# A change to a kernel

A Trainium2 kernel in Tile for eight cores. Each change is traced through the code before it is run; then its result is given, and at the end why.

## The inputs

From the reference program:

~~~python
D_MODEL = 1024
BATCH = 1
SEQ = 1024
DEPTH = 1
D_MIX = D_MODEL
A_HEADS = 8
A_HEAD_DIM = 64
D_A = A_HEADS * A_HEAD_DIM
B_GROUPS = 8
B_GROUP_DIM = 64
D_B = B_GROUPS * B_GROUP_DIM
D_IN = 2 * D_A + D_B
CHUNK = 128
N_EXPERTS = 64
TOP_K = 8
N_EXPERT_GROUPS = 8
TOPK_GROUPS = 4
D_EXPERT = 256
D_SHARED = 256
ROUTED_SCALE = 2.5
EXPERT_BLOCK = 128
EPS = 1e-6
kernel_name = "hybrid_sgu_fnet_moe_encoder"
_drawn_inputs = setup_float32
def setup_float32(seed: int = 0) -> dict:
    key = jax.random.key(0)
    ks = jax.random.split(key, 22)
    f32 = jnp.float32
    L = DEPTH
    def nrm(k, shape, scale):
        return jax.random.normal(k, shape, f32) * scale
    return {
        "x": jax.random.normal(ks[0], (BATCH, SEQ, D_MODEL), f32),
        "norm1_g": 1.0 + nrm(ks[1], (L, D_MODEL), 0.01),
        "w_in": nrm(ks[2], (L, D_MODEL, D_IN), D_MODEL ** -0.5),
        "sgu_ln_g": 1.0 + nrm(ks[3], (L, D_A), 0.01),
        "sgu_ln_b": nrm(ks[4], (L, D_A), 0.02),
        "w_spatial": nrm(ks[5], (L, A_HEADS, CHUNK, CHUNK), CHUNK ** -0.5),
        "b_spatial": 1.0 + nrm(ks[6], (L, A_HEADS, CHUNK), 0.01),
        "out_norm_a_g": 1.0 + nrm(ks[7], (L, D_A), 0.01),
        "out_norm_b_g": 1.0 + nrm(ks[8], (L, D_B), 0.01),
        "w_out": nrm(ks[9], (L, D_MIX, D_MODEL), D_MIX ** -0.5),
        "norm2_g": 1.0 + nrm(ks[10], (L, D_MODEL), 0.01),
        "w_router": nrm(ks[11], (L, D_MODEL, N_EXPERTS), D_MODEL ** -0.5),
        "router_bias": nrm(ks[12], (L, N_EXPERTS), 0.01),
        "w_gate": nrm(ks[13], (L, N_EXPERTS, D_MODEL, D_EXPERT), D_MODEL ** -0.5),
        "w_up": nrm(ks[14], (L, N_EXPERTS, D_MODEL, D_EXPERT), D_MODEL ** -0.5),
        "w_down": nrm(ks[15], (L, N_EXPERTS, D_EXPERT, D_MODEL), D_EXPERT ** -0.5),
        "ws_gate": nrm(ks[16], (L, D_MODEL, D_SHARED), D_MODEL ** -0.5),
        "ws_up": nrm(ks[17], (L, D_MODEL, D_SHARED), D_MODEL ** -0.5),
        "ws_down": nrm(ks[18], (L, D_SHARED, D_MODEL), D_SHARED ** -0.5),
        "final_norm_g": 1.0 + nrm(ks[19], (D_MODEL,), 0.01),
    }
def setup_float32(seed=0):
    import zlib
    import numpy as np
    out = dict(_drawn_inputs(seed))
    spreads = {}
    factors = {}
    for name, (base, spread) in spreads.items():
        noise = np.random.default_rng([zlib.crc32(name.encode()), seed]).standard_normal(out[name].shape)
        drawn = base * np.exp(spread * noise) if base else spread * noise
        out[name] = __import__('jax').numpy.asarray(drawn.astype(out[name].dtype))
    for name, factor in factors.items():
        out[name] = (out[name] * factor).astype(out[name].dtype)
    return out
def setup_inputs():
    return {k: jnp.asarray(v).astype(jnp.bfloat16) for k, v in setup_float32(0).items()}
~~~

## The kernel

This version passes the check below.

~~~python
import ml_dtypes
import numpy as np
from concourse import bass, mybir
from concourse.libnrt import PhysicalAddress, get_dma_mask_from_physical, logical_to_physical_core_id
BF = mybir.dt.bfloat16
F16 = mybir.dt.float16
F32 = mybir.dt.float32
I32 = mybir.dt.int32
U32 = mybir.dt.uint32
OP = mybir.AluOpType
AF = mybir.ActivationFunctionType
AX = mybir.AxisListType
ALL = ("core_a", "core_b", "hbm")
G8 = [list(range(8))]
EPS = 1e-6
RT1024 = 1024 ** -0.5
RT512 = 512 ** -0.5
NB = 2
HC = 128
CAP = NB * HC
CC = HC // 16
def input_shard_spec():
    return {
        "x": (None, ALL, None),
        "w_gate": (None, ALL, None, None),
        "w_up": (None, ALL, None, None),
        "w_down": (None, ALL, None, None),
    }
def _tables():
    bf = ml_dtypes.bfloat16
    k = np.arange(1024)
    ang = 2 * np.pi * ((k[:, None] * k[None, :]) % 1024) / 1024.0
    C, S = np.cos(ang) / 16.0, np.sin(ang) / 16.0
    dft = np.zeros((8, 128, 8, 256), np.float32)
    for c in range(8):
        for t in range(8):
            dft[c, :, t, 0:128] = C[t * 128:(t + 1) * 128, c * 128:(c + 1) * 128]
            dft[c, :, t, 128:256] = S[t * 128:(t + 1) * 128, c * 128:(c + 1) * 128]
    d = np.arange(64)
    a64 = 2 * np.pi * ((d[:, None] * d[None, :]) % 64) / 64.0
    cd = np.kron(np.eye(2), np.cos(a64)) / 16.0
    sd = -np.kron(np.eye(2), np.sin(a64)) / 16.0
    i = np.arange(128)
    ident = np.eye(128)
    upper = (i[:, None] < i[None, :]).astype(np.float32)
    ones = np.ones((128, 128))
    rep = (i[:, None] % 16 == i[None, :] % 16).astype(np.float32)
    cst = np.concatenate([ident, cd, sd, upper, ones, rep], axis=1).astype(np.float16)
    sel = np.zeros((8, 512), np.float32)
    for h in range(8):
        sel[h, h * 64:(h + 1) * 64] = 1
    fc = np.zeros((128, 128), np.float32)
    fc[:, 0:16] = np.arange(16)[None, :]
    tri = (np.arange(8)[None, :] < np.arange(8)[:, None]).astype(np.float32)
    fc[:, 16:80] = tri.reshape(1, 64)
    fc[:, 80:88] = i[:, None] + 128 * np.arange(8)[None, :] + 1
    fc[:, 88:96] = (i[:, None] // 16 == np.arange(8)[None, :])
    fc[:, 96] = 1025 + i
    fc[:, 97] = 1153 + i
    fc[:, 98:114] = np.arange(16)[None, :] - 256
    return dft.astype(np.float16), cst, sel.astype(bf), fc
def kernel(tc, ins, outs):
    nc = tc.nc
    dft_np, cst_np, sel_np, fc_np = _tables()
    dft_d = nc.inline_tensor(dft_np, name="dft_tab")
    cst_d = nc.inline_tensor(cst_np, name="cst_tab")
    sel_d = nc.inline_tensor(sel_np, name="sel_tab")
    fc_d = nc.inline_tensor(fc_np, name="fc_tab")
    part = nc.dram_tensor("part", [1280, 1024], BF)
    dall = nc.dram_tensor("dall", [8, 128, 1024], BF)
    pid = nc.sync.partition_id()
    V, S, T, P, SY = nc.vector, nc.scalar, nc.tensor, nc.gpsimd, nc.sync
    with tc.sbuf_pool(name="sb", bufs=1) as sb, tc.sbuf_pool(name="rot", bufs=2) as rot, \
            tc.psum_pool(name="p1", bufs=4) as p1, tc.psum_pool(name="p2", bufs=2) as p2:
        def b1(shape, dtype=F32, name="b1"):
            return p1.tile(shape, dtype, tag="b1", name=name)
        def b2(shape, dtype=F32, name="b2"):
            return p2.tile(shape, dtype, tag="b2", name=name)
        def st(shape, dtype, name):
            return sb.tile(shape, dtype, name=name)
        ph1 = tc.sbuf_pool(name="ph1", bufs=1)
        ph1p = ph1.__enter__()
        def st1(shape, dtype, name):
            return ph1p.tile(shape, dtype, name=name)
        def expert_tiles(e, pool):
            res = []
            for lst, nm, src, shp in ((wg, "wg", "w_gate", [128, 8, 256]), (wu, "wu", "w_up", [128, 8, 256]),
                                      (wd, "wd", "w_down", [128, 2, 1024])):
                t = pool.tile(shp, BF, name="%s%d" % (nm, e))
                lst.append(t)
                res.append((t, src, e))
            return res
        def load_part(p, after=None):
            big(p[0][:], ins[p[1]][0, p[2]].rearrange("(k p) n -> p k n", p=128), after)
        def load_expert(e, pool, after=None):
            for p in expert_tiles(e, pool):
                load_part(p, after)
        e2w, scat, last_y = [], [], [None]
        paced, depth = [], [3]
        def big(out, in_, after=None):
            d = SY.dma_start(out=out, in_=in_)
            if after is not None:
                tc.add_manual_dep(d.ins, after.ins.name,
                                  mybir.DependencyInfo(mybir.DependencyClass.Sync, mybir.DependencyReason.DATA),
                                  reason="let the exchange go first")
            if len(paced) >= depth[0]:
                tc.add_manual_dep(d.ins, paced[-depth[0]].ins.name,
                                  mybir.DependencyInfo(mybir.DependencyClass.Sync, mybir.DependencyReason.DATA),
                                  reason="pace the loads")
            paced.append(d)
        x = st([128, 1024], BF, "x")
        SY.dma_start(out=x[:], in_=ins["x"][0])
        cst = st([128, 768], F16, "cst")
        S.dma_start(out=cst[:], in_=cst_d[:, :])
        vec = st1([24, 128], BF, "vec")
        S.dma_start(out=vec[0:8, :], in_=ins["norm1_g"][0].rearrange("(k p) -> k p", p=128))
        warm = st([128, 1], F32, "warm")
        V.memset(warm[:], 0.25)
        S.activation(warm[:], warm[:], AF.Gelu)
        zero = st([128, 1024], BF, "zero")
        V.memset(zero[:], 0.0)
        wtile = zero[:, 0:512]
        def warm_pe(n):
            pwm = b1([128, 512])
            for i in range(n):
                T.matmul(pwm[:], lhsT=wtile[:, 0:128], rhs=wtile, start=(i == 0), stop=(i == n - 1))
        warm_pe(11)
        win = st1([128, 8, 1536], BF, "win")
        win_v = ins["w_in"][0].rearrange("(k p) n -> p k n", p=128)
        def load_win(c0):
            for k0 in (0, 4):
                big(win[:, k0:k0 + 4, c0:c0 + 512], win_v[:, k0:k0 + 4, c0:c0 + 512])
        load_win(1024)
        SY.dma_start(out=vec[8:16, :], in_=ins["norm2_g"][0].rearrange("(k p) -> k p", p=128))
        SY.dma_start(out=vec[16:20, :], in_=ins["out_norm_a_g"][0].rearrange("(k p) -> k p", p=128))
        SY.dma_start(out=vec[20:24, :], in_=ins["out_norm_b_g"][0].rearrange("(k p) -> k p", p=128))
        load_win(512)
        g2t = st([128, 8], BF, "g2t")
        SY.dma_start(out=g2t[:], in_=ins["norm2_g"][0].rearrange("(p k) -> p k", k=8))
        rows = st1([1, 3072], BF, "rows")
        SY.dma_start(out=rows[:, 2048:2560], in_=ins["sgu_ln_g"][0:1, :])
        SY.dma_start(out=rows[:, 2560:3072], in_=ins["sgu_ln_b"][0:1, :])
        wsp = st1([128, 8, 128], BF, "wsp")
        SY.dma_start(out=wsp[:], in_=ins["w_spatial"][0].rearrange("h (a b) q -> (h a) b q", b=8))
        sel = st1([8, 512], BF, "sel")
        SY.dma_start(out=sel[:], in_=sel_d[:, :])
        bsp = st1([8, 128], BF, "bsp")
        SY.dma_start(out=bsp[:], in_=ins["b_spatial"][0])
        dft = st1([128, 8, 256], F16, "dft")
        big(dft[:], dft_d[bass.ds(pid, 1)].rearrange("o p t f -> (o p) t f"))
        wout = st1([128, 8, 1024], BF, "wout")
        wr = st([128, 8, 64], BF, "wr")
        rb = st([128, 64], BF, "rb")
        fc = st([128, 128], F32, "fc")
        wsgu = st([128, 8, 512], BF, "wsgu")
        wsd = st([128, 2, 1024], BF, "wsd")
        wg, wu, wd = [], [], []
        def load_shared(part_no, after):
            if part_no >= 2:
                f = part_no - 2
                big(wsd[:, f, :], ins["ws_down"][0, f * 128:(f + 1) * 128, :], after)
                return
            v = ins[("ws_gate", "ws_up")[part_no]][0].rearrange("(p k) n -> p k n", k=8)
            for k0 in (0, 4):
                big(wsgu[:, k0:k0 + 4, part_no * 256:part_no * 256 + 256], v[:, k0:k0 + 4, :], after)
        def load_rest(after):
            for k0 in (0, 4):
                big(win[:, k0:k0 + 4, 0:512], win_v[:, k0:k0 + 4, 0:512], after)
            SY.dma_start(out=rows[:, 0:1024], in_=ins["norm2_g"][0:1, :])
            SY.dma_start(out=rows[:, 1024:2048], in_=ins["final_norm_g"][:].unsqueeze(0))
            wout_v = ins["w_out"][0].rearrange("(k p) n -> p k n", p=128)
            for k0 in (0, 2, 4, 6):
                big(wout[:, k0:k0 + 2, :], wout_v[:, k0:k0 + 2, :])
            SY.dma_start(out=wr[:], in_=ins["w_router"][0].rearrange("(p k) n -> p k n", k=8))
            SY.dma_start(out=rb[:], in_=ins["router_bias"][0].partition_broadcast(128))
            SY.dma_start(out=fc[:], in_=fc_d[:, :])
            for e in range(2):
                load_expert(e, sb)
            e2w.extend(expert_tiles(2, sb))
            load_part(e2w[0])
        gub = [[st([128, CAP], F32, "gu%d%d" % (i, j)) for j in range(2)] for i in range(2)]
        for i in range(2):
            for j in range(2):
                P.memset(gub[i][j][:], 0.0)
        ident = cst[:, 0:128]
        cdm, sdm = cst[:, 128:256], cst[:, 256:384]
        upper, ones, repm = cst[:, 384:512], cst[:, 512:640], cst[:, 640:768]
        identf = st([128, 128], F32, "identf")
        P.tensor_copy(identf[:], ident)
        wrf = st([128, 8, 64], F32, "wrf")
        identb = st([128, 128], BF, "identb")
        V.tensor_copy(identb[:], ident)
        mhalf_t = st([128, 1], F32, "mhalf")
        P.memset(mhalf_t[:], -0.5)
        mhalf = mhalf_t[:]
        def rstd_of(mean_sq, name, other=EPS):
            r = st([128, 1], F32, name)
            V.tensor_scalar(r[:], mean_sq, other, None, OP.add)
            P.tensor_tensor(r[:], r[:], mhalf, OP.pow)
            return r
        junk = st([128, 1024], BF, "junk")
        ss1 = st([128, 1], F32, "ss1")
        S.activation(junk[:], x[:], AF.Square, scale=RT1024, accum_out=ss1[:])
        r1 = rstd_of(ss1[:], "r1")
        xs = st1([128, 1024], F16, "xs")
        S.activation(xs[:, 0:512], x[:, 0:512], AF.Copy, scale=r1[:])
        V.tensor_scalar(xs[:, 512:1024], x[:, 512:1024], r1[:], None, OP.mult)
        pv = b1([128, 8], BF)
        T.transpose(pv[:], vec[0:8, :], identb[0:8, 0:8])
        gcol = st([128, 24], F32, "gcol")
        g1t = st([128, 8], F32, "g1t")
        V.tensor_copy(g1t[:], pv[:])
        g1c, g2c, gac, gbc = g1t[:], g2t[:], gcol[:, 16:20], gcol[:, 20:24]
        px = b1([128, 8, 128], F16)
        for k in range(8):
            T.transpose(px[:, k, :], xs[:, k * 128:(k + 1) * 128], ident)
        xT = st1([128, 8, 128], F16, "xT")
        for k0 in (0, 4):
            V.tensor_tensor(xT[:, k0:k0 + 4, :], px[:, k0:k0 + 4, :],
                            g1c[:, k0:k0 + 4].unsqueeze(2).to_broadcast([128, 4, 128]), OP.mult)
        def proj(c0):
            ps = b1([128, 512])
            for k in range(8):
                T.matmul(ps[:], lhsT=xT[:, k, :], rhs=win[:, k, c0:c0 + 512], start=(k == 0), stop=(k == 7))
            return ps
        pz = proj(1024)
        zb = st1([128, 512], F16, "zb")
        S.copy(zb[:, 0:256], pz[:, 0:256])
        zcopy = V.tensor_copy(zb[:, 256:512], pz[:, 256:512])
        load_rest(zcopy)
        zall = st1([128, 8, 512], F16, "zall")
        with tc.collective(replica_groups=G8, shared_outs=[zall[:]], sems=1) as cc:
            (rs,) = cc.sems
            n = cc.remote_dma_broadcast_einops(zall[:], zb[:], remote_sem=rs, repeat="R p f -> S p R f")
            cc.wait_inc(rs, n, acquire=[zall[:]])
        g2r = st([128, 1024], BF, "g2r")
        fg = st([128, 512], BF, "fg")
        lng = st1([128, 512], BF, "lng")
        lnb = st1([128, 512], BF, "lnb")
        oner = st1([1, 128], BF, "oner")
        V.memset(oner[:], 1.0)
        def row_bcast(i):
            dst = (lng[:], lnb[:], g2r[:, 0:512], g2r[:, 512:1024], fg[0:64, :], fg[64:128, :])[i]
            c0 = (2048, 2560, 0, 512, 1024, 1536)[i]
            pr0 = b1([128, 512])
            T.matmul(pr0[:], lhsT=oner[:], rhs=rows[:, c0:c0 + 512], start=True, stop=True)
            S.copy(dst, pr0[:] if i < 4 else pr0[(i - 4) * 64:(i - 3) * 64, :])
        row_bcast(0)
        row_bcast(1)
        pvv = proj(512)
        v = st1([128, 512], F32, "v")
        S.activation(v[:], pvv[:], AF.Gelu)
        wst = st1([128, 8, 128], BF, "wst")
        pw = b1([128, 8, 128], BF)
        for h_ in range(8):
            T.transpose(pw[:, h_, :], wsp[:, h_, :], identb[:])
        V.tensor_copy(wst[:].rearrange("q h (a b) -> q b h a", b=8), pw[:].rearrange("q b (h a) -> q b h a", h=8))
        pv2 = b1([128, 24], BF)
        T.transpose(pv2[:], vec[:], identb[0:24, 0:24])
        V.tensor_copy(gcol[:], pv2[:])
        bst = st([128, 6], F32, "bst")
        V.bn_stats(bst[:], v[:])
        mv = st([128, 2], F32, "mv")
        V.bn_aggr(mv[:], bst[:])
        rv = st([128, 1], F32, "rv")
        V.tensor_scalar(rv[:], mv[:, 1:2], EPS, None, OP.add)
        P.tensor_tensor(rv[:], rv[:], mhalf, OP.pow)
        vn = st1([128, 512], F32, "vn")
        V.scalar_tensor_tensor(vn[:], v[:], mv[:, 0:1], lng[:], OP.subtract, OP.mult)
        vl = st1([128, 512], F16, "vl")
        V.scalar_tensor_tensor(vl[:], vn[:], rv[:], lnb[:], OP.mult, OP.add)
        warm_pe(8)
        ab = st1([128, 4, 256], F16, "ab")
        for j2 in range(2):
            pab = b1([128, 2, 256])
            for jj in range(2):
                j = j2 * 2 + jj
                for t in range(8):
                    T.matmul(pab[:, jj, :], lhsT=zall[:, t, j * 128:(j + 1) * 128], rhs=dft[:, t, :],
                             start=(t == 0), stop=(t == 7))
            if j2 == 0:
                V.tensor_copy(ab[:, 0:2, :], pab[:])
            else:
                S.copy(ab[:, 2:4, :], pab[:])
        pu = proj(0)
        u = st1([128, 512], F16, "u")
        S.activation(u[:], pu[:], AF.Gelu)
        pm = b1([128, 512])
        T.matmul(pm[:], lhsT=bsp[:], rhs=sel[:], start=True, stop=False)
        for h_ in range(8):
            T.matmul(pm[:, h_ * 64:(h_ + 1) * 64], lhsT=wst[:, h_, :], rhs=vl[:, h_ * 64:(h_ + 1) * 64],
                     start=False, stop=(h_ == 7))
        ya = st1([128, 512], F16, "ya")
        V.tensor_tensor(ya[:], pm[:], u[:], OP.mult)
        pya = b1([128, 4, 128], F16)
        for j in range(4):
            T.transpose(pya[:, j, :], ya[:, j * 128:(j + 1) * 128], ident)
        yaT = st1([128, 4, 128], F16, "yaT")
        V.tensor_tensor(yaT[:], pya[:], gac.unsqueeze(2).to_broadcast([128, 4, 128]), OP.mult)
        pyb = b1([128, 4, 128])
        T.matmul(pyb[:], lhsT=cdm, rhs=ab[:, :, 0:128], start=True, stop=False)
        T.matmul(pyb[:], lhsT=sdm, rhs=ab[:, :, 128:256], start=False, stop=True)
        ybT = st1([128, 4, 128], F16, "ybT")
        V.tensor_tensor(ybT[:], pyb[:], gbc.unsqueeze(2).to_broadcast([128, 4, 128]), OP.mult)
        sqb = st1([128, 4, 128], BF, "sqb")
        S.activation(sqb[:], pyb[:], AF.Square, scale=RT512)
        ssa = st([128, 1], F32, "ssa")
        S.activation(junk[:, 0:512], ya[:], AF.Square, scale=RT512, accum_out=ssa[:])
        ra = rstd_of(ssa[:], "ra")
        h = st([128, 1024], F32, "h")
        po = b2([128, 1024])
        for hf in range(2):
            for j in range(4):
                T.matmul(po[:, hf * 512:(hf + 1) * 512], lhsT=yaT[:, j, :],
                         rhs=wout[:, j, hf * 512:(hf + 1) * 512], start=(j == 0), stop=(j == 3))
            sl = slice(hf * 512, (hf + 1) * 512)
            V.scalar_tensor_tensor(h[:, sl], po[:, sl], ra[:], x[:, sl], OP.mult, OP.add)
        pss = b1([128, 1])
        for j in range(4):
            T.matmul(pss[:], lhsT=sqb[:, j, :], rhs=ones[:, 0:1], start=(j == 0), stop=(j == 3))
        rbn = rstd_of(pss[:], "rbn")
        po2 = b2([128, 1024])
        for hf in range(2):
            for j in range(4):
                T.matmul(po2[:, hf * 512:(hf + 1) * 512], lhsT=ybT[:, j, :],
                         rhs=wout[:, 4 + j, hf * 512:(hf + 1) * 512], start=(j == 0), stop=(j == 3))
        ss2 = st([128, 2], F32, "ss2")
        for hf in range(2):
            sl = slice(hf * 512, (hf + 1) * 512)
            V.scalar_tensor_tensor(h[:, sl], po2[:, sl], rbn[:], h[:, sl], OP.mult, OP.add)
            S.activation(junk[:, sl], h[:, sl], AF.Square, scale=RT1024, accum_out=ss2[:, hf:hf + 1])
        S.activation(warm[:], ss2[:, 1:2], AF.Sigmoid)
        for i in range(2, 6):
            row_bcast(i)
        P.tensor_copy(wrf[:], wr[:])
        ss2t = st([128, 1], F32, "ss2t")
        V.tensor_scalar(ss2t[:], ss2[:, 0:1], EPS, None, OP.add)
        r2 = rstd_of(ss2[:, 1:2], "r2", ss2t[:])
        ph1.__exit__(None, None, None)
        ph3 = tc.sbuf_pool(name="ph3", bufs=1)
        ph3p = ph3.__enter__()
        rcva = ph3p.tile([128, 8192], BF, name="rcv")
        rcv = [rcva[:, i * 4096:(i + 1) * 4096].rearrange("p (r f) -> p r f", r=8) for i in range(2)]
        xrp_cm = tc.sbuf_pool(name="xrp", bufs=8)
        xrp = xrp_cm.__enter__()
        ph2 = tc.sbuf_pool(name="ph2", bufs=1)
        ph2p = ph2.__enter__()
        hn16 = st([128, 1024], BF, "hn16")
        for hf in range(2):
            sl = slice(hf * 512, (hf + 1) * 512)
            V.scalar_tensor_tensor(hn16[:, sl], h[:, sl], r2[:], g2r[:, sl], OP.mult, OP.mult)
        gall = st([128, 8, 8], F32, "gall")
        cc_cm = tc.collective(replica_groups=G8, shared_outs=[dall[:], gall[:]], sems=2)
        cc = cc_cm.__enter__()
        s0, s1 = cc.sems
        n0 = cc.remote_dma_broadcast_einops(dall[:].rearrange("r p f -> p r f"), hn16[:],
                                            remote_sem=s0, repeat="R p f -> S p R f")
        hnf = st([128, 8, 128], F32, "hnf")
        hnT = st([128, 8, 128], BF, "hnT")
        for hf in range(2):
            ph = b1([128, 4, 128])
            for j in range(4):
                k = hf * 4 + j
                T.transpose(ph[:, j, :], h[:, k:1024:8], identf[:])
            V.tensor_tensor(hnf[:, hf * 4:hf * 4 + 4, :], ph[:],
                            g2c[:, hf * 4:hf * 4 + 4].unsqueeze(2).to_broadcast([128, 4, 128]), OP.mult)
        plg = b1([128, 64])
        for k in range(8):
            T.matmul(plg[:], lhsT=hnf[:, k, :], rhs=wrf[:, k, :], start=(k == 0), stop=(k == 7))
        sc = st([128, 8, 8], F32, "sc")
        S.activation(sc[:].rearrange("p g e -> p (g e)"), plg[:], AF.Sigmoid, scale=r2[:])
        S.activation(warm[:], sc[:, 0, 0:1], AF.Silu)
        bi = st([128, 8, 8], F32, "bi")
        V.tensor_tensor(bi[:].rearrange("p g e -> p (g e)"), sc[:].rearrange("p g e -> p (g e)"), rb[:], OP.add)
        m8 = st([128, 8, 8], F32, "m8")
        for g in range(8):
            V.max(m8[:, g, :], bi[:, g, :])
        gs = st([128, 8], F32, "gs")
        V.tensor_tensor(gs[:], m8[:, :, 0], m8[:, :, 1], OP.add)
        t4 = st([128, 8], F32, "t4")
        V.max(t4[:], gs[:])
        V.memset(t4[:, 4:8], 3e38)
        rg = st([128, 8], F32, "rg")
        V.match_replace(rg[:], t4[:], gs[:], -3e38)
        V.tensor_scalar(rg[:], rg[:], -2e38, -1e30, OP.is_ge, OP.mult)
        mk = st([128, 8, 8], F32, "mk")
        V.tensor_tensor(mk[:], bi[:], rg[:].unsqueeze(2).to_broadcast([128, 8, 8]), OP.add)
        t8 = st([128, 8], F32, "t8")
        V.max(t8[:], mk[:])
        rep = st([128, 8, 8], F32, "rep")
        V.match_replace(rep[:], t8[:], mk[:], -3e38)
        wt = st([128, 64], F32, "wt")
        wsum = st([128, 1], F32, "wsum")
        V.scalar_tensor_tensor(wt[:], rep[:].rearrange("p g e -> p (g e)"), -2e38,
                               sc[:].rearrange("p g e -> p (g e)"), OP.is_lt, OP.mult, accum_out=wsum[:])
        V.reciprocal(wsum[:], wsum[:])
        gates = st([128, 64], F32, "gates")
        gates_i = V.tensor_scalar(gates[:], wt[:], wsum[:], 2.5, OP.mult, OP.mult)
        n1 = cc.remote_dma_broadcast_einops(gall[:], gates[:], remote_sem=s1,
                                            rearrange="R p (S e) -> S p R e")
        cc.wait_inc(s0, n0, acquire=[dall[:]])
        cc.wait_inc(s1, n1, acquire=[gall[:]])
        cc_cm.__exit__(None, None, None)
        part_v = part[:, :].rearrange("(t p) f -> p t f", p=128)
        depth[0] = 2
        load_part(e2w[1], gates_i)
        load_part(e2w[2], gates_i)
        for t0 in (0, 2, 4):
            big(part_v[:, t0:t0 + 2, :], zero[:].unsqueeze(1).to_broadcast([128, 2, 1024]), gates_i)
        msk = st([128, 8, 8], BF, "msk")
        V.tensor_scalar(msk[:], gall[:], 0.0, None, OP.is_gt)
        ppos = b1([128, 8, 8])
        T.matmul(ppos[:], lhsT=upper, rhs=msk[:], start=True, stop=False)
        for t in (0, 1, 2, 4, 5, 6):
            end = 4 if t < 4 else 8
            T.matmul(ppos[:, t + 1:end, :], lhsT=ones,
                     rhs=msk[:, t, :].unsqueeze(1).to_broadcast([128, end - t - 1, 8]),
                     start=False, stop=(t == 6))
        pcnt = b1([1, NB, 8])
        for t in range(8):
            T.matmul(pcnt[:, t // 4, :], lhsT=ones[:, 0:1], rhs=msk[:, t, :], start=(t % 4 == 0), stop=(t % 4 == 3))
        cnt = st([1, 8], I32, "cnt")
        cntf = st([1, 8], I32, "cntf")
        V.tensor_reduce(cntf[:], pcnt[:].rearrange("p b e -> p e b"), AX.X, OP.max)
        most = st([1, 1], I32, "most")
        V.tensor_reduce(most[:], pcnt[:].rearrange("p b e -> p (b e)"), AX.X, OP.max)
        V.tensor_scalar(cnt[:], cntf[:], 1, HC, OP.max, OP.min)
        posi = st([128, 8, 8], I32, "posi")
        V.scalar_tensor_tensor(posi[:], msk[:], -4096.0, ppos[:], OP.mult, OP.add)
        pr = st([128, 8, 8], I32, "pr")
        pq = st([128, 8, 8], I32, "pq")
        V.tensor_scalar(pq[:], posi[:], 4, None, OP.arith_shift_right)
        V.tensor_scalar(pr[:], posi[:], 15, None, OP.bitwise_and)
        oa = st([128, 8, 8, 16], F16, "oa")
        oq = st([128, 8, 8, CC], F16, "oq")
        ob = st([128, 8, 8, 2, CC], F16, "ob")
        io = fc[:, 0:16]
        io2 = fc[:, 98:98 + CC]
        dm = fc[:, 88:96]
        xm = st([128, NB, 8, 2 * CC], F16, "xm")
        gsl = st([128, NB, 8], F32, "gsl")
        vsl = st([128, NB, 8], F32, "vsl")
        sidx = st([128, NB, 8], U32, "sidx")
        tmp = st([128, 2, NB * 8, CC], F32, "tmp")
        gidx = st([128, NB, 8], U32, "gidx")
        emp = st([128, NB, 8], F32, "emp")
        def behind(d, first):
            tc.add_manual_dep(d.ins, first.ins.name,
                              mybir.DependencyInfo(mybir.DependencyClass.NoSync, mybir.DependencyReason.DATA),
                              reason="the token lists first")
        def dispatch(rnd):
            pqr = pq
            if rnd:
                V.tensor_scalar(pqx[:], pq[:], CC * rnd, None, OP.subtract)
                pqr = pqx
            for t0 in (0, 4):
                ts = slice(t0, t0 + 4)
                bc = [128, 4, 8, 16]
                bq = [128, 4, 8, CC]
                V.tensor_tensor(oq[:, ts, :, :], pqr[:, ts, :].unsqueeze(3).to_broadcast(bq),
                                io2.unsqueeze(1).unsqueeze(1).to_broadcast(bq), OP.is_equal)
                P.tensor_tensor(ob[:, ts, :, 1, :], oq[:, ts, :, :],
                                gall[:, ts, :].unsqueeze(3).to_broadcast(bq), OP.mult)
                o_i = V.tensor_tensor(oa[:, ts, :, :], pr[:, ts, :].unsqueeze(3).to_broadcast(bc),
                                io.unsqueeze(1).unsqueeze(1).to_broadcast(bc), OP.is_equal)
                for t in range(t0, t0 + 4):
                    a_i = S.activation(ob[:, t, :, 0, :], oq[:, t, :, :], AF.Copy, scale=fc[:, 80 + t:81 + t])
            px0 = b1([128, NB, 8, 2 * CC])
            for t in range(8):
                T.matmul(px0[:, t // 4], lhsT=oa[:, t, :, :].rearrange("p e r -> p (e r)"),
                         rhs=ob[:, t, :, :, :].rearrange("p e a c -> p (e a c)"), start=(t % 4 == 0),
                         stop=(t % 4 == 3))
            V.tensor_tensor(xm[:], px0[:], dm.unsqueeze(1).unsqueeze(3).to_broadcast([128, NB, 8, 2 * CC]), OP.mult)
            pidx = b1([128, NB * 8, 2, CC])
            t_i = T.matmul(pidx[:], lhsT=repm, rhs=xm[:], start=True, stop=True)
            dmb = dm.unsqueeze(1).to_broadcast([128, NB * 8, CC])
            V.tensor_tensor(tmp[:, 0], pidx[:, :, 0, :], dmb, OP.mult)
            V.tensor_reduce(vsl[:].rearrange("p b e -> p (b e)"), tmp[:, 0], AX.X, OP.add)
            g_i = V.tensor_scalar(gidx[:], vsl[:], -1.0, 0.0, OP.add, OP.max)
            behind(V.tensor_tensor(tmp[:, 1], pidx[:, :, 1, :], dmb, OP.mult), g_i)
            V.tensor_reduce(gsl[:].rearrange("p b e -> p (b e)"), tmp[:, 1], AX.X, OP.add)
            for b in range(NB):
                V.tensor_scalar(emp[:, b, :], vsl[:, b, :], 0.0, fc[:, 96 + b:97 + b], OP.is_equal, OP.mult)
            v_i = V.scalar_tensor_tensor(sidx[:], vsl[:], -1.0, emp[:], OP.add, OP.add)
            return t_i, a_i, v_i, o_i
        pqx = st([128, 8, 8], I32, "pqx")
        E = mybir.EngineType
        def load_counts(engines):
            return nc.values_load_multi_w_load_instructions(
                cnt[0:1, :], engines=engines, min_val=1, max_val=HC,
                skip_runtime_bounds_check_because="clamped to 1..HC when written")
        def shapes(eng, e0, base, dim, vals):
            return eng.move_shape([eng.shape_register(base + e0 + i) for i in range(4)],
                                  [((1, vals[e0 + i]), dim) for i in range(4)])
        _, counts_t = load_counts([E.PE])
        shapes(T, 0, 8, (128, 1), counts_t)
        shapes(T, 0, 0, (HC, NB), counts_t)
        t_i, a_i, v_i, o_i = dispatch(0)
        for t0 in (6, 7):
            big(part_v[:, t0, :], zero[:], v_i)
        load_expert(3, ph2p)
        drows = dall[:].rearrange("r p f -> (r p) f")
        xrs, xgs, hTs, halves, last_g = {}, {}, {}, ([], []), []
        def gather(e, behind=None, spare=False):
            for b in range(NB):
                xr = rcva[:, b * 1024:(b + 1) * 1024] if spare else xrp.tile([128, 1024], BF, name="xr")[:]
                g_i = P.indirect_dma_start(
                    out=xr, out_offset=None, in_=drows,
                    in_offset=bass.IndirectOffsetOnAxis(ap=gidx[:, b, e:e + 1], axis=0))
                if behind is not None:
                    tc.add_manual_dep(g_i.ins, behind.ins.name,
                                      mybir.DependencyInfo(mybir.DependencyClass.NoSync, mybir.DependencyReason.DATA),
                                      reason="the scatter goes first")
                last_g.append(g_i)
                xrs[e, b, spare] = xr
        def turn(e, dyn=True):
            xg = rot.tile([128, 8, CAP], BF, name="xg")
            def ts_(ap):
                return ap.shape_from_register(T.shape_register(8 + e)) if dyn else ap
            for b in range(NB):
                xr = xrs.pop((e, b, not dyn))
                pt = b1([128, 8, 128], BF)
                for k in range(8):
                    T.matmul(ts_(pt[:, k, :]), lhsT=xr[:, k * 128:(k + 1) * 128], rhs=ts_(identb[:]),
                             start=True, stop=True, is_transpose=True)
                for eng, copy, k0 in ((V, V.tensor_copy, 0), (S, lambda o, i: S.activation(o, i, AF.Copy), 4)):
                    dst, src = xg[:, k0:k0 + 4, b * 128:(b + 1) * 128], pt[:, k0:k0 + 4, :]
                    if dyn:
                        dst = dst.shape_from_register(eng.shape_register(8 + e))
                        src = src.shape_from_register(eng.shape_register(16 + e))
                    copy(dst, src)
            xgs[e] = xg
        def gate_up(e, dyn=True):
            xg = xgs.pop(e)
            hT = rot.tile([128, 2, CAP], BF, name="hT")
            def ts_(ap):
                return ap.shape_from_register(T.shape_register(e)) if dyn else ap
            def ss_(ap):
                return ap.shape_from_register(S.shape_register(e)) if dyn else ap
            pgu = [b1([128, 2, CAP]) for _ in range(2)]
            for i, (w, fn) in enumerate(((wg, AF.Silu), (wu, AF.Copy))):
                for f in range(2):
                    for k in range(8):
                        T.matmul(ts_(pgu[f][:, i, :]),
                                 lhsT=w[e][:, k, f * 128:(f + 1) * 128],
                                 rhs=ts_(xg[:, k, :]),
                                 start=(k == 0), stop=(k == 7))
                    S.activation(ss_(gub[f][i][:]), ss_(pgu[f][:, i, :]), fn)
                    if i:
                        V.tensor_tensor(hT[:, f, :], gub[f][0][:], gub[f][1][:], OP.mult)
            hTs[e] = hT
        def down(e):
            hT = hTs.pop(e)
            for b in range(NB):
                pd = b2([128, 1024])
                for hf in range(2):
                    for f in range(2):
                        T.matmul(pd[:, hf * 512:(hf + 1) * 512], lhsT=hT[:, f, b * 128:(b + 1) * 128],
                                 rhs=wd[e][:, f, hf * 512:(hf + 1) * 512], start=(f == 0), stop=(f == 1))
                y = rot.tile([128, 1024], BF, name="y", bufs=4)
                V.tensor_scalar(y[:, 0:512], pd[:, 0:512], gsl[:, b, e:e + 1], None, OP.mult)
                S.activation(y[:, 512:1024], pd[:, 512:1024], AF.Copy, scale=gsl[:, b, e:e + 1])
                sca = P.indirect_dma_start(out=part[:, :],
                                           out_offset=bass.IndirectOffsetOnAxis(ap=sidx[:, b, e:e + 1], axis=0),
                                           in_=y[:], in_offset=None, compute_op=OP.add)
                scat.append(sca)
                for other in halves[1 - b]:
                    tc.declare_no_dep(sca.ins, other, reason="the halves hold distinct tokens")
                halves[b].append(sca.ins)
        lds, (most_v,) = nc.values_load_multi_w_load_instructions(
            most[0:1, 0:1], engines=[E.PE, E.Activation, E.DVE, E.Pool], min_val=0, max_val=512)
        lds2, counts = load_counts([E.Activation, E.DVE])
        for ds, order in ((lds, {E.PE: t_i, E.Activation: a_i, E.DVE: v_i}), (lds2, {E.Activation: a_i, E.DVE: o_i})):
            for d in ds:
                if d.ins.engine in order:
                    behind(d, order[d.ins.engine])
        for e0 in (0, 4):
            for eng in (V, S):
                ms = (shapes(eng, e0, 8, (CAP, 4), counts), shapes(eng, e0, 16, (128, 4), counts))
                if e0 and eng is V:
                    for m in ms:
                        behind(m, v_i)
            shapes(S, e0, 0, (HC, NB), counts)
        for m in (shapes(T, 4, 8, (128, 1), counts_t), shapes(T, 4, 0, (HC, NB), counts_t)):
            behind(m, t_i)
        for e in range(4):
            gather(e)
        for e in range(4, 8):
            load_expert(e, ph2p, after=last_g[1])
        with tc.If(most_v > HC):
            _, full = nc.values_load_multi_w_load_instructions(
                cntf[0:1, :], engines=[E.PE, E.Activation, E.DVE, E.Pool], min_val=0, max_val=512)
            for rnd in range(1, 512 // HC):
                with tc.If(most_v > HC * rnd):
                    dispatch(rnd)
                    for e in range(8):
                        with tc.If(full[e] > HC * rnd):
                            gather(e, spare=True)
                            turn(e, dyn=False)
                            gate_up(e, dyn=False)
                            down(e)
            dispatch(0)
        warm_pe(7)
        turn(0)
        gather(4)
        for e in range(8):
            gate_up(e)
            if e + 1 < 8:
                turn(e + 1)
            if e + 5 < 8:
                gather(e + 5)
            down(e)
            if e == 4:
                S.copy(hnT[:], hnf[:])
            if e in (5, 6):
                tick = st([128, 1], F32, f"tick{e}")
                tick_i = P.memset(tick[:], 0.0)
                behind(tick_i, scat[-1])
                if e == 6:
                    depth[0] = 4
                for part_no in ((0,), (1, 2, 3))[e - 5]:
                    load_shared(part_no, tick_i)
        ph2.__exit__(None, None, None)
        tail = tc.sbuf_pool(name="tail", bufs=1)
        tailp = tail.__enter__()
        fall = tailp.tile([128, 2, 8, 512], BF, name="fall")
        cc_cm = tc.collective(replica_groups=G8, shared_outs=rcv + [fall[:]], sems=8)
        cc = cc_cm.__enter__()
        warm_pe(2)
        part_s = part[0:1024, :].rearrange("(s i p) (c f) -> i c p s f", i=2, p=64, c=2)
        quarters = [(i, slice(j * 256, (j + 1) * 256)) for i in range(2) for j in range(2)]
        ns = []
        for q, (i, js) in enumerate(quarters):
            ns.append(cc.remote_dma_broadcast_einops(rcv[i][:, :, js], part_s[i][:, :, :, js], remote_sem=cc.sems[q],
                                                     rearrange="R c p S f -> S (c p) R f"))
        for q, (i, js) in enumerate(quarters):
            cc.wait_inc(cc.sems[q], ns[q], acquire=[rcv[i][:, :, js]])
        pcs = [[b1([128, 256]) for _ in range(2)] for _ in range(2)]
        def cols(c, j):
            return slice(c * 512 + j * 256, c * 512 + j * 256 + 256)
        def resid(i):
            for j in range(2):
                for c in range(2):
                    T.matmul(pcs[i][j][c * 64:(c + 1) * 64, :], lhsT=identf[:, i * 64:(i + 1) * 64],
                             rhs=h[:, cols(c, j)], start=True, stop=False)
        def warm_b2(n):
            pwm = b2([128, 512])
            for i in range(n):
                T.matmul(pwm[:], lhsT=wtile[:, 0:128], rhs=wtile, start=(i == 0), stop=(i == n - 1))
        pg = b2([128, 2, 256])
        for g in range(2):
            for k in range(8):
                m_i = T.matmul(pg[:, g, :], lhsT=hnT[:, k, :], rhs=wsgu[:, k, g * 256:(g + 1) * 256],
                               start=(k == 0), stop=(k == 7))
            resid(g)
        sg = st([128, 256], F32, "sg")
        S.activation(sg[:], pg[:, 0, :], AF.Silu, scale=r2[:])
        sh = st([128, 256], BF, "sh")
        V.scalar_tensor_tensor(sh[:], pg[:, 1, :], r2[:], sg[:], OP.mult, OP.mult)
        psh = b2([128, 2, 128], BF)
        for f in range(2):
            T.transpose(psh[:, f, :], sh[:, f * 128:(f + 1) * 128], identb[:])
        shT = st([128, 2, 128], BF, "shT")
        V.tensor_copy(shT[:], psh[:])
        warm_b2(4)
        rep64 = st([128, 128], F32, "rep64")
        for c in range(2):
            V.tensor_tensor(rep64[:, c * 64:(c + 1) * 64], identf[:, 0:64], identf[:, 64:128], OP.add)
        for i in range(2):
            for f in range(2):
                for j in range(2):
                    for c in range(2):
                        T.matmul(pcs[i][j][c * 64:(c + 1) * 64, :], lhsT=shT[:, f, i * 64:(i + 1) * 64],
                                 rhs=wsd[:, f, cols(c, j)], start=False, stop=False)
        ssf = st([128, 2, 2], F32, "ssf")
        rf = st([128, 2], F32, "rf")
        fin = st([128, 2, 512], BF, "fin")
        eps_t = st([128, 1], F32, "eps")
        V.memset(eps_t[:], EPS)
        S.activation(warm[:], shT[:, 0, 0:1], AF.Sqrt, scale=0.0)
        tmp = st([128, 2, 512], F32, "tmp")
        def stat(i):
            pst = b2([128, 1])
            for j in range(2):
                t = T.matmul(pst[:], lhsT=rep64[:], rhs=ssf[:, i, j:j + 1], start=(j == 0), stop=(j == 1))
            S.activation(rf[:, i:i + 1], pst[:], AF.Sqrt, bias=eps_t[:])
            V.reciprocal(rf[:, i:i + 1], rf[:, i:i + 1])
            V.tensor_scalar(fin[:, i, 0:256], tmp[:, i, 0:256], rf[:, i:i + 1], None, OP.mult)
            S.activation(fin[:, i, 256:512], tmp[:, i, 256:512], AF.Copy, scale=rf[:, i:i + 1])
            return t
        warm_b2(1)
        for i in range(2):
            for j in range(2):
                js = slice(j * 256, (j + 1) * 256)
                if not i and j:
                    warm_b2(1)
                for r in range(8):
                    m_i = T.matmul(pcs[i][j][:], lhsT=ident, rhs=rcv[i][:, r, js], start=False, stop=(r == 7))
                    if i and not j and r == 0:
                        t_s = stat(0)
                    if i:
                        behind(m_i, t_s)
                S.activation(junk[:, js], pcs[i][j][:], AF.Square, scale=RT1024, accum_out=ssf[:, i, j:j + 1])
                V.tensor_tensor(tmp[:, i, js], pcs[i][j][:], fg[:, js], OP.mult)
        stat(1)
        pieces = [(i, slice(j * 256, (j + 1) * 256)) for i in range(2) for j in range(2)]
        out_v = outs[0][0].rearrange("(r i p) (c f) -> i c p r f", i=2, p=64, c=2)
        for arm in tc.SwitchCoreId([mybir.EngineType.Pool], n=128):
            r = arm.logical % 8
            base = arm.logical - r
            phys = [logical_to_physical_core_id(base + q, arm.node_id_4) for q in range(8)]
            mask = [get_dma_mask_from_physical(p_, phys[0]) for p_ in phys]
            dst = PhysicalAddress.from_phys(phys[0], node_id=arm.node_id_4)
            for q, (i, js) in enumerate(pieces):
                cc.remote_dma(fall[:, i, r, js], fin[:, i, js], remote_sem=cc.sems[4 + q], pid=dst.pnc,
                              routing_id=dst.rid, dma_engine_mask=mask[r])
            if r == 0:
                for q, (i, js) in enumerate(pieces):
                    cc.wait_inc(cc.sems[4 + q], sum(bin(m).count("1") for m in mask), acquire=[fall[:, i, :, js]])
        cc_cm.__exit__(None, None, None)
        with tc.If(SY.partition_id() == 0):
            for i, js in pieces:
                for c in range(2):
                    SY.dma_start(out=out_v[i, c][:, :, js], in_=fall[c * 64:(c + 1) * 64, i, :, js])
        tail.__exit__(None, None, None)
        xrp_cm.__exit__(None, None, None)
        ph3.__exit__(None, None, None)
~~~

## The check

Each version is built for the chip and then run in the instruction-level simulator with its race detector on. The run must end, and the outputs must be finite and agree with the reference within bounds. A version can fail by a data race, a semaphore race, a deadlock, NaN or inf, wrong values, a read of memory that it has not written, or a refusal by the build. The simulator fills memory that was never written with NaN and refuses most reads of bytes that still belong to an earlier tile. Tile gives a tile its slot at its first write; tiles of one tag take their slots in the order in which the code first writes them, while other ready work may be reordered; a deadlock over slots is found when the kernel is built.

## Change 1, to the kernel above

~~~diff
--- before.py
+++ after.py
@@ -42,8 +42,8 @@
     sd = -np.kron(np.eye(2), np.sin(a64)) / 16.0
     i = np.arange(128)
     ident = np.eye(128)
-    upper = (i[:, None] < i[None, :]).astype(np.float32)
-    ones = np.ones((128, 128))
+    ones = (i[:, None] // 64 == i[None, :] // 64).astype(np.float32)
+    upper = (i[:, None] < i[None, :]) * ones
     rep = (i[:, None] % 16 == i[None, :] % 16).astype(np.float32)
     cst = np.concatenate([ident, cd, sd, upper, ones, rep], axis=1).astype(np.float16)
     sel = np.zeros((8, 512), np.float32)
@@ -315,9 +315,11 @@
                          rhs=wout[:, j, hf * 512:(hf + 1) * 512], start=(j == 0), stop=(j == 3))
             sl = slice(hf * 512, (hf + 1) * 512)
             V.scalar_tensor_tensor(h[:, sl], po[:, sl], ra[:], x[:, sl], OP.mult, OP.add)
+        one16 = st([128, 1], F16, "one16")
+        V.memset(one16[:], 1.0)
         pss = b1([128, 1])
         for j in range(4):
-            T.matmul(pss[:], lhsT=sqb[:, j, :], rhs=ones[:, 0:1], start=(j == 0), stop=(j == 3))
+            T.matmul(pss[:], lhsT=sqb[:, j, :], rhs=one16[:], start=(j == 0), stop=(j == 3))
         rbn = rstd_of(pss[:], "rbn")
         po2 = b2([128, 1024])
         for hf in range(2):
@@ -411,14 +413,15 @@
         V.tensor_scalar(msk[:], gall[:], 0.0, None, OP.is_gt)
         ppos = b1([128, 8, 8])
         T.matmul(ppos[:], lhsT=upper, rhs=msk[:], start=True, stop=False)
-        for t in (0, 1, 2, 4, 5, 6):
-            end = 4 if t < 4 else 8
-            T.matmul(ppos[:, t + 1:end, :], lhsT=ones,
-                     rhs=msk[:, t, :].unsqueeze(1).to_broadcast([128, end - t - 1, 8]),
+        for t in range(7):
+            T.matmul(ppos[:, t + 1:8, :], lhsT=ones,
+                     rhs=msk[:, t, :].unsqueeze(1).to_broadcast([128, 7 - t, 8]),
                      start=False, stop=(t == 6))
-        pcnt = b1([1, NB, 8])
-        for t in range(8):
-            T.matmul(pcnt[:, t // 4, :], lhsT=ones[:, 0:1], rhs=msk[:, t, :], start=(t % 4 == 0), stop=(t % 4 == 3))
+        pcnt8 = b1([1, NB, 8, 8])
+        for b in range(NB):
+            T.matmul(pcnt8[:, b], lhsT=ones[:, b * 64:b * 64 + 1], rhs=msk[:], start=True, stop=True)
+        pcnt = st([1, NB, 8], F32, "pcnt")
+        V.tensor_reduce(pcnt[:], pcnt8[:].rearrange("p b t e -> p b e t"), AX.X, OP.add)
         cnt = st([1, 8], I32, "cnt")
         cntf = st([1, 8], I32, "cntf")
         V.tensor_reduce(cntf[:], pcnt[:].rearrange("p b e -> p e b"), AX.X, OP.max)
@@ -467,9 +470,10 @@
                     a_i = S.activation(ob[:, t, :, 0, :], oq[:, t, :, :], AF.Copy, scale=fc[:, 80 + t:81 + t])
             px0 = b1([128, NB, 8, 2 * CC])
             for t in range(8):
-                T.matmul(px0[:, t // 4], lhsT=oa[:, t, :, :].rearrange("p e r -> p (e r)"),
-                         rhs=ob[:, t, :, :, :].rearrange("p e a c -> p (e a c)"), start=(t % 4 == 0),
-                         stop=(t % 4 == 3))
+                for b in range(NB):
+                    half = slice(b * 64, (b + 1) * 64)
+                    T.matmul(px0[:, b], lhsT=oa[half, t, :, :].rearrange("p e r -> p (e r)"),
+                             rhs=ob[half, t, :, :, :].rearrange("p e a c -> p (e a c)"), start=(t == 0), stop=(t == 7))
             V.tensor_tensor(xm[:], px0[:], dm.unsqueeze(1).unsqueeze(3).to_broadcast([128, NB, 8, 2 * CC]), OP.mult)
             pidx = b1([128, NB * 8, 2, CC])
             t_i = T.matmul(pidx[:], lhsT=repm, rhs=xm[:], start=True, stop=True)
@@ -633,6 +637,8 @@
         for q, (i, js) in enumerate(quarters):
             ns.append(cc.remote_dma_broadcast_einops(rcv[i][:, :, js], part_s[i][:, :, :, js], remote_sem=cc.sems[q],
                                                      rearrange="R c p S f -> S (c p) R f"))
+            for sca in halves[1 - i]:
+                tc.declare_no_dep(cc.last_trigger.ins, sca, reason="the halves hold distinct tokens")
         for q, (i, js) in enumerate(quarters):
             cc.wait_inc(cc.sems[q], ns[q], acquire=[rcv[i][:, :, js]])
         pcs = [[b1([128, 256]) for _ in range(2)] for _ in range(2)]
~~~

### Trace

1. The diff, hunk by hunk.
 - `_tables`: `ones` becomes block diagonal over 64-partition halves. `upper` is masked by it. Both are slices of `cst` (F16).
 - `pss`: the all-ones column comes from a new SBUF tile `one16` [128,1] F16.
 - `ppos`: one chain over t = 0..6 with end 8, instead of two chains of four tiles.
 - `pcnt`: a PSUM tile `pcnt8` [1,2,8,8] (tag b1, 512 B), then a VectorE reduce into SBUF `pcnt` [1,2,8] F32.
 - `dispatch`: `px0` is formed by 16 matmuls over 64 partitions, with t outer and b inner.
 - Tail: `declare_no_dep` between each quarter's trigger and the scatters of the other half.

2. Tables. `(i[:, None] < i[None, :]) * ones` is bool times float32, shape [128,128], and the `concatenate` widths do not change. Does any reader still need the full matrix? The readers of `ones` are `pss`, `ppos` and `pcnt`. All three are edited, and `repm` comes from the separate `rep`. This closes.

3. `pss`. `V.memset(one16[:], 1.0)` writes all 128 partitions before the matmul reads them. The tile has its own name, so its slot is not shared. The stationary operand is BF and the moving one F16, which are the types that `sqb` and `cst` had. The sum over all 512 features is kept: four j, K=128.

4. `ppos`. The first matmul gives each token the count of earlier tokens of its half in its own tile; its `start=True` covers all 64 columns.
 - t=0 adds tile 0's per-half count to tiles 1..7, with rhs [128,7,8].
 - t=3 adds to tiles 4..7, with rhs [128,4,8].
 - t=6 adds to tile 7, with rhs [128,1,8] and `stop`.
 The position is therefore the rank inside the half, at most 511. Only one group uses this bank, and its bits are set after the first matmul, so the adds accumulate. The -4096 shift and the `io2` offset of -256 sixteens agree as before. This closes.

5. `pcnt8`. `ones[:, b * 64:b * 64 + 1]` is column 0 or column 64, which is 1 on partitions 0..63 or 64..127. The output `pcnt8[:, b]` is [1,8,8] from rhs [128,8,8], 64 columns each. Both matmuls have `start=True` in one bank. Does the second damage the first? The Trainium skill (the PSUM page) says that first_mm clears bits over the bank and not data, and group b=0 is already finished with a single matmul. Its 64 values stay. The reduce reads one PSUM operand and writes F32 to SBUF. Innermost t has stride 8, and the output is [1,2,8]. `cntf` and `most` then read an SBUF `pcnt` that has been written. This closes.

6. `px0` shapes. `CC = HC // 16` = 8, so `px0` is [128, 2, 8, 16] F32 = 1024 B per partition, inside one 2 KiB bank. Columns 0..127 are b=0 and 128..255 are b=1. Each matmul has M = 8·16 = 128 and N = 8·2·8 = 128. The operands `oa[half, t]` and `ob[half, t]` start at partition 0 or 64 on both sides, a legal start. The readers' types are unchanged.

7. `px0` flags, run by hand. In the old lines b = t // 4, so group 0 ran t=0..3 to its end before group 1 began. In the new loop `start=(t == 0)` is evaluated for both b in turn:
 - t=0, b=0: first_mm clears the bank's bits and writes columns 0..127 with tile 0, partitions 0..63. Bits 0..127 are set.
 - t=0, b=1: first_mm in the same bank, over the same four quadrants (M=128). It clears all bits of the bank, 0..127 included, then writes 128..255 and sets those bits.
 - t=1, b=0: `start=False`. Bits 0..127 are clear, so this matmul overwrites instead of adding.
 - t=1, b=1: bits 128..255 are set, so it adds.
 - t=4, b=0: bits were set again at t=1, so it adds.
 - t=7: both add and stop.
 Does anything separate the two groups? The zero region is the whole 2 KiB bank whichever columns are written, and `px0` is one tile in one bank. Both outputs span partitions 0..127, so the quadrants coincide. The question does not close: b=0 loses its t=0 product on every schedule.

8. What the loss does. The t=0, b=0 product carries tokens 0..63 (`fc[:, 80]` = i + 1). Their slots in block 0 receive no index and no gate, so `vsl` = 0 there. Then `emp` = 1025 + i, and `sidx` becomes a row from 1024 up, in the discard area. `gidx` is clamped to 0, a valid row, and `gsl` = 0. Everything stays finite and in bounds. No later pass restores them, since `dispatch(0)` is the only list used by the main loop, and a re-run has the same flags. The owner core of every expert does the same, so tokens 0..63 lose the routed sum of all eight experts, scaled by 2.5. Only the residual and the shared expert remain in those 64 output rows. After the final norm this differs strongly, not by rounding.

9. A second property of the same loop: K=64 at partitions 0 and 64 are different row tiles, and both write one bank and one set of quadrants. The PSUM page of the Trainium skill warns that TensorE writes from different row tiles may not hit the same bank at the same time, and may raise a collision. The matmuls for b=0 and b=1 are adjacent, with only queue order between them, so on the chip this is a hazard. Whether the simulator's detector overlaps two TensorE row tiles is not shown. It remains a possible earlier failure (B), less certain than step 7.

10. Tail. `part_s` maps row = s·128 + i·64 + p, so quarter i reads only tokens whose partition half is i. `halves[b]` scatters tokens of half b, plus rows 1024..1279, which the view `part[0:1024, :]` excludes. Could the trigger of quarter i miss a needed writer? Scatters of `halves[i]` are kept as dependencies, the last being expert 7's, and the zero fills precede the scatters. The rows are disjoint by token, even with the lost ones sent above 1023. `cc.last_trigger` is a builder attribute whose definition is left out; the call follows each broadcast, so it would name that quarter's trigger. No fault shows here.

11. Space and slots. `one16` and `pcnt` are small. `pcnt8` replaces `pcnt` under tag b1 in the same order, and `ppos` is read by `posi` before its slot is needed again. The b1 tag gains no extra live tile.

12. Weighing. The certain fault is step 7: the second `start=True` in the shared bank clears group 0's written bits, and t=1 overwrites tile 0's list. By those bits the rows for tokens 0..63 would be finite but wrong. The row-tile bank conflict of step 9 is the rival that could be reported sooner. The forecast is wrong values.

Verdict before the run: it gives wrong values (chance of passing: 4 in 100).

### Result

The version failed with a data race.

~~~text
concourse.bass_interp.WorkerRaceCondition: Worker process crashed during simulation: 1 (exit code 1), 2 (exit code 1), 3 (exit code 1), 4 (exit code 1), 5 (exit code 1), 6 (exit code 1), 7 (exit code 1), 8 (exit code 1)
Worker 1 raised bass_rust.PsumBankConflict: PSUM bank conflict (core 0): PE WRITE(b1_603) and the earlier PE WRITE(b1_603) both use PSUM bank 1, partitions 0-31, and nothing orders them: the earlier instruction is PE instruction #306 and engine PE is only synchronized with PE instructions through #304. PSUM collision: two Tensor Engine matmuls from different row tiles (stationary operands at SBUF partitions 0 and 64, tiling mode 64x128) write the same PSUM bank quadrant (partitions 0-127 and 0-127) without ordering. The PE array runs different row tiles of one tiling mode concurrently; on trn2 [cut]
Prior Instruction I-604 :  PE Matmult wait:S[Pool_88]>=13 out=[dt.float32@b1_603_set:[[256, 128], [1, 128]]] in=[dt.float16@ob_551_set:[[1024, 64], [1, 128]], dt.float16@oa_549_set:[[1024, 64], [1, 128]]] start_tensor_calc=True stop_tensor_calc=False tile_size=(64, 128) tile_position=(0, 0) ldweights=False  layer=timed_kernel
Current Instruction I-605 :  PE Matmult out=[dt.float32@b1_603_set+128:[[256, 128], [1, 128]]] in=[dt.float16@ob_551_set+65536:[[1024, 64], [1, 128]], dt.float16@oa_549_set+65536:[[1024, 64], [1, 128]]] start_tensor_calc=True stop_tensor_calc=False tile_size=(64, 128) tile_position=(64, 0) ldweights=False  layer=timed_kernel
Prior Instruction Traceback:
File "kernel.py", line 502, in kernel
t_i, a_i, v_i, o_i = dispatch(0)
File "kernel.py", line 475, in dispatch
T.matmul(px0[:, b], lhsT=oa[half, t, :, :].rearrange("p e r -> p (e r)"),
~~~

## Trying a fix

Step 9 found this: the message's I-604 and I-605 are the t=0 matmuls for b=0 and b=1, at tile positions (0, 0) and (64, 0), both writing bank 1 through `b1_603`. Each half needs its own PSUM tile, which also removes step 7's shared zero region.

~~~diff
--- before.py
+++ after.py
@@ -469,11 +469,12 @@
                 for t in range(t0, t0 + 4):
                     a_i = S.activation(ob[:, t, :, 0, :], oq[:, t, :, :], AF.Copy, scale=fc[:, 80 + t:81 + t])
-            px0 = b1([128, NB, 8, 2 * CC])
+            px0 = [b1([128, 8, 2 * CC]) for _ in range(NB)]
             for t in range(8):
                 for b in range(NB):
                     half = slice(b * 64, (b + 1) * 64)
-                    T.matmul(px0[:, b], lhsT=oa[half, t, :, :].rearrange("p e r -> p (e r)"),
+                    T.matmul(px0[b][:], lhsT=oa[half, t, :, :].rearrange("p e r -> p (e r)"),
                              rhs=ob[half, t, :, :, :].rearrange("p e a c -> p (e a c)"), start=(t == 0), stop=(t == 7))
-            V.tensor_tensor(xm[:], px0[:], dm.unsqueeze(1).unsqueeze(3).to_broadcast([128, NB, 8, 2 * CC]), OP.mult)
+            for b in range(NB):
+                V.tensor_tensor(xm[:, b], px0[b][:], dm.unsqueeze(2).to_broadcast([128, 8, 2 * CC]), OP.mult)
             pidx = b1([128, NB * 8, 2, CC])
             t_i = T.matmul(pidx[:], lhsT=repm, rhs=xm[:], start=True, stop=True)
~~~

Two live tiles never share a bank, so each bank sees one row tile and one accumulation group, and every t adds. `dispatch` now takes three b1 tiles against four slots, and both products are read before their slots return, so no slot deadlock is expected. The chief remaining risk is the tail: `declare_no_dep` against scatters of the other half has not yet been reached by a run, though the rows are disjoint. Chance of passing: 80 in 100.

The patched version passed the check.

The run confirms that the version passes with one `b1` tile per half, and that the tail's `declare_no_dep`, `pcnt8` and `one16` fail no check; it was not run on a chip. It cures the fault and keeps the whole change, adding no order between the row tiles. It gives up one more `b1` slot during `dispatch` and makes the `xm` product two VectorE instructions. No other printed place needs mending.

## Why change 1 failed

The rule is that TensorE writes from different row tiles of one tiling mode must not meet in one bank and quadrant without ordering, and disjoint columns do not help. It comes from the Trainium skill's PSUM page, which measured error 1004 for such writes at four or more fp32 columns; here there are 128, so a chip would be harmed. Before the change each `px0` matmul took all 128 partitions, so there was one row tile, and queue order was enough.

The trace in hindsight. Step 9 named the very pair and bank but left it as "less certain than step 7", saying "Whether the simulator's detector overlaps two TensorE row tiles is not shown." Step 12 then put step 7 first. This is a measured collision that software must prevent, and the check names a race detector. The access fault arises at the second `px0` matmul, t=0, b=1; step 7's loss first happens at t=1, b=0. The collision comes before that loss.

Step 7's arithmetic agrees with the zero-region rule. No run shows that fault by itself, since the simulation stopped earlier. The patched version has neither fault, because each group now owns a bank.

Step 8's padding is right for block 0, the block that it discusses: `fc[:, 96 + b:97 + b]` gives 1025 + i for b=0, and `sidx` subtracts 1, so the empty slots go to rows from 1024 up. Its consequences were not run either.

To carry over. When a full-height matmul is split into partition halves, each half becomes its own row tile: check that matmuls from different row tiles do not write the same PSUM bank and quadrant with nothing but queue order between them, even at disjoint columns, and rank that ahead of wrong sums that show only in the outputs.
